# A change to a kernel

A Trainium2 kernel in raw Bass. Each change is traced through the code before it is run; then its result is given, and at the end why.

## The inputs

From the reference program:

~~~python
D_MODEL = 1024
BATCH = 1
SEQ = 512
DEPTH = 2
DEC_BATCH = 8
DEC_SEQ = 1
PAST_LEN = 2048
PAGE_SIZE = 128
N_A_LAYERS = DEPTH // 2
N_B_LAYERS = DEPTH - N_A_LAYERS
GROUP_CH = 16
N_GROUPS = D_MODEL // GROUP_CH
STATE_P = 64
DT_MIN = 0.001
DT_MAX = 0.1
N_HEADS = 16
HEAD_NOPE = 64
HEAD_ROPE = 32
HEAD_V = 64
KV_RANK = 256
Q_RANK = 384
ROPE_BASE = 10000.0
Q_BLOCK = 128
D_FF = 2816
FFN_RES = 0.5
EPS = 1e-6
NEG_BIG = -1e30
kernel_name = "yoco_s5_mla_macaron_step"
~~~

The reference program's inputs, by name, type and shape:

~~~text
x_prompt: float32 [1, 512, 1024]
x_sample: float32 [8, 1, 1024]
state_s5_re: float32 [1, 8, 64, 64]
state_s5_im: float32 [1, 8, 64, 64]
cache_ckv: float32 [160, 128, 256]
cache_kpe: float32 [160, 128, 32]
page_table: int32 [8, 16]
ffn_norm: float32 [2, 2, 1024]
ffn_w_gate: float32 [2, 2, 1024, 2816]
ffn_w_up: float32 [2, 2, 1024, 2816]
ffn_w_down: float32 [2, 2, 2816, 1024]
mix_norm: float32 [2, 1024]
s5_a_re: float32 [1, 64, 64]
s5_a_im: float32 [1, 64, 64]
s5_log_dt: float32 [1, 64]
s5_b_re: float32 [1, 64, 64, 16]
s5_b_im: float32 [1, 64, 64, 16]
s5_c_re: float32 [1, 64, 16, 64]
s5_c_im: float32 [1, 64, 16, 64]
s5_d: float32 [1, 1024]
s5_w_glu_v: float32 [1, 1024, 1024]
s5_w_glu_g: float32 [1, 1024, 1024]
mla_w_dq: float32 [1, 1024, 384]
mla_q_norm: float32 [1, 384]
mla_w_uq: float32 [1, 384, 16, 96]
mla_qn_norm: float32 [1, 64]
mla_qr_norm: float32 [1, 32]
mla_w_o: float32 [1, 1024, 1024]
kv_in_norm: float32 [1024]
kv_w_dkv: float32 [1024, 288]
kv_c_norm: float32 [256]
kv_kpe_norm: float32 [32]
kv_w_uk: float32 [256, 16, 64]
kv_w_uv: float32 [256, 16, 64]
~~~

## The kernel

This version passes the check below. Parts that the changes do not touch are left out, as marked.

~~~python
import math
from contextlib import ExitStack
import numpy as np
import concourse.bass as bass
from concourse import mybir
F32 = mybir.dt.float32
F32R = mybir.dt.float32r
I32 = mybir.dt.int32
BF16 = mybir.dt.bfloat16
ALU = mybir.AluOpType
ACT = mybir.ActivationFunctionType
AX = mybir.AxisListType
P = 128
D = 1024
KD = D // P
SEQ = 512
NB = 8
# ... lines 18 to 31 left out
QP = 4
# ... lines 33 to 36 left out
DQ = DN + DR
# ... lines 38 to 70 left out
GROUPS = ((0, 1, 2, 3), (4, 5, 6, 7), (8, 9, 10))
# ... lines 72 to 172 left out
        self.before = [max((m for m in range(n) if self.buf[m] == self.buf[n]), default=None) for n in range(self.n)]
# ... lines 174 to 195 left out
def yoco_step(nc, inp, out):
# ... lines 197 to 202 left out
    with ctx:
# ... lines 204 to 225 left out
        with ExitStack() as s:
            yo, yso = take(s, ("yo", [P, 4, D], F32), ("yso", [NB, D], F32))
# ... lines 228 to 276 left out
        ps = ctx.enter_context(nc.psum_tensor("ps", [P, 8, 512], F32))
# ... lines 278 to 303 left out
        bnat = tmpc[:, 0].rearrange("p r (n c) -> p r n c", c=GC)
        lam, lam_l, fac = prm(8, 2), prm(2, 2), prm(10, 2)
        lam_r, lam_i, fac_r, fac_i = (prm(8 + i) for i in range(4))
        hfirst = (h0[:, 0:HF, :], h0[:, HF:2 * HF, :])
        def wb(k):
            return wb2[:, :, :] if k % 3 == 2 else wba[:, k % 3]
        def plane(j):
            return bp[:, :, j, :, :].rearrange("p t r s -> p r t s")
        uv = cb[2][:, :, :].rearrange("p g r -> p (g r)")[:, 0:RT * NH * DV].rearrange("p (t m) -> p t m", t=RT)
        pb = ta[:, 0, 0:KB]
        pbT = ta[:, 1, 0:NQ * P].rearrange("p (m q) -> p m q", m=NQ)
        kbT = tb[:, 0, 0:4 * P].rearrange("p (g k) -> p g k", g=4)
        of = sq[:, 0, 0:NH // 2 * NB].rearrange("p (i b) -> p i b", b=NB)
        olat = sq[:, 1, 0:RT * NB * NH].rearrange("p (r b h) -> p r b h", r=RT, b=NB)
        ident = cst[:, C_ID:C_ID + P]
        cosT, sinT = cst[:, C_COS:C_COS + TOK], cst[:, C_SIN:C_SIN + TOK]
        w_in = [sem("w_in0"), sem("w_in1")]
        w_hi, w_lo, w_used = sem("w_hi"), sem("w_lo"), sem("w_used")
        x_in = [sem(f"x_in{j}") for j in range(5)]
        c_in, g_in, p_in, g_zero, filled = sem("c_in"), sem("g_in"), sem("p_in"), sem("g_zero"), sem("filled")
        id_in, gf_in, x_free = sem("ident_in"), sem("ffn_gain_in"), sem("x_free")
        g_tr, g_rdy, x_tr, x_upd, sq_rdy, ss_done = (sem(n) for n in ("g_tr", "g_rdy", "x_tr", "x_upd", "sq_rdy", "ss_done"))
        std_rdy, rstd_rdy, rb_rdy = sem("std_rdy"), sem("rstd_rdy"), sem("rb_rdy")
        xn_rdy, xh_rdy, xl_rdy = sem("xn_rdy"), sem("xh_rdy"), sem("xl_rdy")
        f_sig, f_g, f_u, f_t, f_h, f_hi, f_lo, g_sig = (sem(n) for n in ("f_sig", "f_g", "f_u", "f_t", "f_h", "f_hi", "f_lo", "g_sig"))
        m_zero, d_o2, t_in = sem("mla_zero"), sem("dec_o_head"), sem("trig_in")
        dch, ach, gch = sem("dch"), sem("ach"), sem("gch")
        pa, pd = sem("par_act"), sem("par_dve")
        s_in, s_s0, s_tr, s_u, s_z, s_w, s_e, s_ls, s_bb, s_bp, s_ctc, s_sb = (sem("s5_" + n) for n in (
            "in", "state_in", "tr", "u", "param_sb", "prepared", "param_ps", "lam_cols", "bb", "bp", "c_powers", "copied"))
        s_wb, s_x, s_xe, s_sc, s_sn, s_tp, s_ct, s_yp, s_ysp, s_y1, s_y2 = (sem("s5_" + n) for n in (
            "wb", "x", "x_sb", "scan", "sample", "taps_used", "ct", "y_ps", "ys_ps", "y", "y_sq"))
        s_kd, s_y3, s_y4, s_q5, s_q6, s_q7, s_fp, s_fe, s_fo = (sem("s5_" + n) for n in (
            "taps_d", "y_arg", "y_sig", "ys_out", "ys_hi", "ys_lo", "fin_ps", "fin", "fin_out"))
        k_ev, k_n, k_rot, k_rdy, k_ch, k_cl, k_op, k_oe, k_out = (sem("kv_" + n) for n in (
            "copied", "norm", "rot", "rdy", "hi", "lo", "out_ps", "out_sb", "out"))
        q_c, q_p, q_ev, q_ss, q_sd, q_rs, q_rb, q_ro, q_rot, q_rdy = (sem("q_" + n) for n in (
            "down", "tile", "copied", "ss", "std", "roots", "rb", "roped", "rot", "rdy"))
        l_in, l_tr, l_ev, l_q, l_qe, l_pe, l_s, l_rdy = (sem("lat_" + n) for n in (
            "in", "tr", "ev", "q", "q_sb", "qpe", "snew", "rdy"))
        a_k, a_ke, a_v, a_ve, a_mk, a_s, a_m, a_e, a_p, a_t, a_te, a_to, a_o, a_oh, a_ol, a_kp = (sem("att_" + n) for n in (
            "k", "k_sb", "v", "v_sb", "mask", "s", "max", "exp", "p", "tr", "tr_a", "tr_d", "o", "oh", "ol", "kpe"))
        a_qs = [sem("att_qs0"), sem("att_qs1")]
        d_in, d_kin = [sem(f"dec_in{j}") for j in range(3)], [sem(f"pool_in{j}") for j in range(3)]
        d_uv, d_pt, d_t, d_ta, d_td, d_s, d_m, d_e, d_pt2, d_pe, d_o, d_oe, d_rt, d_w, d_we, d_ws, d_wp, d_l, d_fin, d_of, d_oh, d_ol = (
            sem("dec_" + n) for n in ("uv", "pt", "tr", "tr_a", "tr_d", "s", "max", "exp", "p_tr", "p_sb", "o", "o_sb", "rows",
                                      "logw", "w", "w_norm", "w_ps", "lat_ps", "fin", "of", "oh", "ol"))
# ... lines 351 to 356 stand in the diff
        z_seed, z_p5, z_u2, z_sg, z_h = s_ctc, s_sb, s_wb, s_x, s_sc
        now = {"hi": 8, "lo": 2, "used": 4, "up": 1, "xh": 8, "xl": 1, "xf": 10, "ev": 1, "ps": 1, "ph": 1, "hh": 1, "hl": 8, "sum": 11,
               "add": 8, "seed": 8, "p5": 3, "u2": 16, "sg": 16, "h": 8, "in": (IN_0, IN_0)}
        ZB = {}
        for f_, sv_ in SEV.items():
            ZB[f_] = dict(now)
            for what, n_ in sv_.counts().items():
                now[what] = (now[what][0] + n_[0], now[what][1] + n_[1]) if what == "in" else now[what] + n_
        UPD = {"load": 0, "half": 8, "ffn00": 16, "glu": 24, "ffn01": 32, "ffn10": 40, "wo": 48, "ffn11": 56}
        SQ = {"load": 0, "ffn00": 8, "glu": 16, "ffn01": 24, "c": 32, "kp": 34, "ffn10": 35, "dq": 43, "wo": 46}
        HID = {"ffn00": 0, "ffn01": NF, "ffn10": 2 * NF, "ffn11": 3 * NF}
        NORM = {"ffn00": 1, "s5": 2, "ffn01": 3, "kv": 4, "ckv": 5, "mla": 6, "ffn11": 7}
        GEN = {"ffn00": 0, "glu": 8, "ffn01": 16, "kv": 24, "ffn10": 32, "mla": 40, "ffn11": XQ + QT}
        GAIN = {"ffn00": G_FFN[0][0], "s5": G_MIX[0], "ffn01": G_FFN[0][1], "kv": G_KV, "ffn10": G_FFN[1][0],
                "mla": G_MIX[1], "ffn11": G_FFN[1][1]}
        NEXT = {"ffn01": "kv", "ffn10": "mla"}
        XN = {"glu": 0}
        XF = {"glu": 0, "kv": KD - 1, "wo": 2 * (KD - 1)}
        LAYER = {"ffn00": (0, 0), "ffn01": (0, 1), "ffn10": (1, 0), "ffn11": (1, 1)}
        KV = at["kv"]
        DQ0, UQ0, PR0, WO0 = at["dq"], at["uq"], at["quad"], at["wo"]
        def halves(ap):
            return ap.rearrange("p (h t) -> p h t", h=2)
        def banks(b, rows=P):
            return ps[0:rows, b:b + 2, 0:HALF]
        def pieces(cuts, size=QTR):
            got = []
            for t in range(-(-TOK // size)):
                a, e = t * size, min(t * size + size, TOK)
                for n, (lo, hi) in enumerate(cuts):
                    if max(a, lo) < min(e, hi):
                        got.append((t, max(a, lo), min(e, hi), n, max(a, lo) - lo))
            return got
        HALVES, SPLIT = pieces([(0, HALF), (HALF, TOK)]), pieces([(0, SEQ), (SEQ, TOK)])
        def raw_of(name, n):
            sv = SEV[name]
            buf = rw[:, sv.load[n] % 2, :]
            if sv.kind[n][0] == "down":
                _, c, d = sv.kind[n]
                k = 2 * len(GROUPS[c])
                return buf[:, 0:k * 4 * P].rearrange("p (k m) -> p k m", k=k)[:, :, d % 4 * P:d % 4 * P + P]
            pair = buf.rearrange("p (a k m) -> p a k m", a=2, k=KD)
            if sv.kind[n][0] == "plain":
                _, f, mat = sv.kind[n]
                return pair[:, mat, :, f % 2 * P:f % 2 * P + P]
            _, p, j = sv.kind[n]
            if j in (1, 2, 5):
# ... lines 404 to 424 left out
        LAST = len(GROUPS) - 1
        def hid(name, c):
            if c == LAST and name in NEXT:
# ... lines 428 to 430 left out
        T0, T1_ = slice(0, HALF), slice(HALF, TOK)
        C_A, C_E, C_B = 4, 6, 0
        def down_bank(name, c, d):
            return 2 if d % 2 == 0 else 0 if name == "ffn11" and c == LAST else C_E
        DEC = slice(HP * (NQ - 1), P)
# ... lines 436 to 549 left out
        def _(sp):
# ... lines 551 to 590 left out
            def load_seven(name, i):
# ... lines 592 to 598 left out
                if kind[0] == "pair":
                    cols = slice(2 * kind[1] * P, 2 * (kind[1] + 1) * P)
                    for mat, w in enumerate(("ffn_w_gate", "ffn_w_up")):
                        sp.dma_start(rw[:, i % 2, 2 * D * mat:2 * D * (mat + 1)].rearrange("p (k m) -> p k m", k=KD),
                                     inp[w][l, h].rearrange("(k p) f -> p k f", p=P)[:, :, cols]).then_inc(z_in[i % 2], 16)
# ... lines 604 to 622 left out
            for t in range(KD):
                if t >= 2:
                    sp.wait_ge(s_tp, t - 1)
                for g in range(P // GC if t < 2 else P // GC // 2):
                    rows = slice(GC * g, GC * g + GC)
# ... lines 628 to 650 left out
            for j in range(2, NH // 4):
                load(UQ0 + j, (UQ0 + j) % 2, uq[:, :, j * 4 * DQ:(j + 1) * 4 * DQ], QT, 4 * DQ)
            ukd = inp["kv_w_uk"].rearrange("(t p) h d -> p t (h d)", p=P)
            uvd = inp["kv_w_uv"].rearrange("(t p) h d -> p t (h d)", p=P)
            def load_quad(q):
                n, par = PR0 + q, (PR0 + q) % 2
                sp.wait_ge(w_lo, n - 1)
                for o, src in ((0, ukd), (2 * RT, uvd)):
                    sp.dma_start(raw[par][:, o * P:(o + 2 * RT) * P].rearrange("p (t m) -> p t m", t=RT),
                                 src[:, :, 2 * q * P:2 * (q + 1) * P]).then_inc(w_in[par], 16)
            wo = inp["mla_w_o"][0].rearrange("(k p) f -> p k f", p=P)
            load_quad(0)
            load_quad(1)
            def nope_rows(i):
                for h in range(2):
                    sp.dma_start(qs[0:DN, 2 * (i % 2) + h, :], qq[DN * h:DN * h + DN, i, 0:SEQ]).then_inc(a_qs[i % 2], 16)
            def rope_rows(i):
                sp.wait_ge(q_rdy, i // 2 + 1)
                for h in range(2):
                    r0 = DN * h + DR * (i % 2)
                    sp.dma_start(qs[DN:DQ, 2 * (i % 2) + h, :], qq[r0:r0 + DR, NH // 2 + i // 2, 0:SEQ]).then_inc(a_qs[i % 2], 16)
            number, caches = page_loader(sp, d_in, range(SP_PG), range(SP_PG - 1))
            sp.wait_ge(q_ev, NQT)
            nope_rows(0)
            sp.wait_ge(q_ss, NQT)
            for j in range(4):
                sp.dma_start(kk[DN:DQ, j, :], kpT[DN:DQ, 0:SEQ]).then_inc(a_kp, 16)
            nope_rows(1)
            rope_rows(0)
            rope_rows(1)
            for i in range(2, NH // 2):
                if i % 2 == 0 and i // 2 + 1 < NH // 4:
                    load_quad(i // 2 + 1)
                elif i % 2 == 0:
                    load(WO0, WO0 % 2, wo[:, :, 0:P], KD)
                sp.wait_ge(a_s, (i - 1) * NSS)
                nope_rows(i)
                rope_rows(i)
                if i - 2 < AHEAD:
                    number(i - 2)
            load(WO0 + 1, (WO0 + 1) % 2, wo[:, :, P:2 * P], KD)
            caches()
            sp.wait_ge(d_o, NB - 2)
            sp.dma_start(uv[:, :, :], uvd).then_inc(d_uv, 16)
            for d in range(2, KD - 2):
                load(WO0 + d, (WO0 + d) % 2, wo[:, :, d * P:d * P + P], KD)
            sp.wait_ge(d_ol, 1)
            load_seven("ffn11", 0)
# ... lines 699 to 711 stand in the diff
        def _(act):
            own = Chain(act, ach)
            run = nc.scalar.activation
            act.dma_start(cst[:, 0:P], inp["consts"][:, 0:P]).then_inc(id_in, 16)
            act.dma_start(cst[:, P:C_COS], inp["consts"][:, P:C_COS]).then_inc(c_in, 16)
            act.dma_start(cst[:, C_ST:C_COLS], inp["consts"][:, C_ST:C_COLS]).then_inc(c_in, 16)
            act.dma_start(cst[0:NG, C_COS:C_COS + D], inp["consts"][0:NG, C_GRP:C_ALL]).then_inc(c_in, 16)
            for r, nm_ in enumerate(("re", "im")):
                act.dma_start(prm(r), inp[f"s5_a_{nm_}"][0]).then_inc(p_in, 16)
            act.dma_start(prm(2)[:, 0:1], inp["s5_log_dt"][0].rearrange("(g a) -> g a", a=1)).then_inc(p_in, 16)
            act.dma_start(pt[:, :], inp["page_table"].rearrange("b (g a) -> a (b g)", a=1)).then_inc(d_pt, 16)
            def hi(n, par_, width=None):
                if isinstance(n, int) and n >= total:
                    return
                size = slots.nk[n] * P if width is None else width
                act.wait_ge(w_in[par_], slots.arrived(n))
                if n >= 2:
                    act.wait_ge(w_used, n - 1)
                run(wh[par_][:, 0:size], raw[par_][:, 0:size], ACT.Copy).then_inc(w_hi, 1)
            def his(n, width=None):
                hi(n, n % 2, width)
            def his_q(n):
                act.wait_ge(w_in[n % 2], slots.arrived(n))
                act.wait_ge(w_used, n - 1)
                for part in query_cols(n % 2):
                    last = run(part(wh), part(raw, True), ACT.Copy)
                last.then_inc(w_hi, 1)
            def hi_loop(n0, i, step, size):
                par_ = n0 % 2
                act.wait_ge(w_in[par_], i * (8 * step) + slots.arrived(n0))
                act.wait_ge(w_used, i * step + (n0 - 1))
                run(wh[par_][:, 0:size], raw[par_][:, 0:size], ACT.Copy).then_inc(w_hi, 1)
            def square(tick, par_, src, upd):
                act.wait_ge(upd[0], upd[1])
                if not (isinstance(tick, int) and tick < 2):
                    act.wait_ge(ss_done, tick - 1)
                run(sq[0:src.shape[0], par_, 0:TOK], src, ACT.Square).then_inc(sq_rdy, 1)
            def std(tick, width, n):
                act.wait_ge(ss_done, tick)
                run(sd[:, 0:QTR], ps[:, 4, 0:QTR], ACT.Sqrt, bias=epsc[:, 0:1], scale=1.0 / width).then_inc(std_rdy, 1)
            def high(name, k):
                g = GAIN[name]
                run(xh[:, k, :], x[:, k, :], ACT.Copy, scale=gain[:, g + k:g + k + 1]).then_inc(xh_rdy, 1)
            def high_freed(name, stage):
                for k in range(KD - 1):
                    act.wait_ge(x_free, XF[stage] + k + 1)
                    high(name, k)
            act.wait_ge(filled, 2)
# ... lines 760 to 787 left out
            def seven(name):
# ... lines 789 to 799 left out
                for c, group in enumerate(GROUPS):
                    apart = c == LAST and name in NEXT
                    for p in group:
# ... lines 803 to 823 left out
                            continue
                        g, u = gbuf(p), ubufs(p)
                        seven_hi(name, n0 + 2)
                        if r == 0:
                            act.wait_ge(z_used, Z["used"] + sv.done[n0 - 1])
                            act.wait_ge(z_ph, Z["ph"] + 2)
                            hidden_hi(0, 0)
                            operand(O_B22, 4)
                            operand(O_T4, 5)
                        for mat in range(2):
                            act.wait_ge(z_used, Z["used"] + sv.done[n0] - 1 + mat)
                            if r == 0:
                                act.wait_ge(z_ev, Z["ev"] + 4 * PLAIN - 1)
                            else:
                                act.wait_ge(z_h, Z["h"] + 3 * r)
                            run(ps[:, C_B + mat, T0], ps[:, C_A + mat, T0], ACT.Copy).then_inc(z_seed, 1)
                        if apart and p == group[-1]:
                            hidden_hi(p - 2, c)
                        seven_hi(name, n0 + 3)
                        if r == 0:
                            act.wait_ge(z_ph, Z["ph"] + 4)
                            hidden_hi(1, 0)
                        elif p > group[0] and not apart:
                            hidden_hi(p - 1, c)
                        for mat in range(2):
                            act.wait_ge(z_used, Z["used"] + sv.done[n0 + 1] - 1 + mat)
                            if mat == 0:
                                act.wait_ge(z_hl, Z["hl"] + 2 * (p - 1))
                            run(u[:, 1, :] if mat else g[:, 1, T1_], ps[:, C_E + mat, T0], ACT.Copy).then_inc(z_p5, 1)
                        seven_hi(name, n0 + 4)
                        if apart and p == group[-1]:
                            hidden_hi(p - 1, c)
                        for mat in range(2):
                            act.wait_ge(z_used, Z["used"] + sv.done[n0 + 2] - 1 + mat)
                            run(u[:, 0, :] if mat else g[:, 0, T1_], ps[:, C_B + mat, T0], ACT.Copy).then_inc(z_u2, 1)
                        seven_hi(name, n0 + 5)
                        act.wait_ge(z_used, Z["used"] + sv.done[n0 + 3] - 1)
                        run(g[:, 0, T0], ps[:, C_A, T0], ACT.Silu).then_inc(z_sg, 1)
                        seven_hi(name, n0 + 6)
                        seven_hi(name, n0 + 7)
                        seven_hi(name, n0 + 8)
                        act.wait_ge(z_add, Z["add"] + 4 * r + 3)
                        run(g[:, :, T1_], g[:, :, T1_], ACT.Silu).then_inc(z_sg, 1)
                        act.wait_ge(z_used, Z["used"] + sv.done[n0 + 6] - 1)
                        run(g[:, 1, T0], ps[:, C_B, T0], ACT.Silu, scale=-1.0).then_inc(z_sg, 1)
                    act.wait_ge(z_h, Z["h"] + 3 * (rounds(group[-1]) + 1))
                    hidden_hi(group[-1], c)
# ... lines 871 to 876 stand in the diff
                                his(AFTER[name])
                            act.wait_ge(x_upd, UPD[name] + d + 1)
                            high(NEXT[name], d)
                            square(SQ[name] + d, (SQ[name] + d) % 2, x[:, d, :], (x_upd, UPD[name] + d + 1))
                if name == "ffn10":
                    act.wait_ge(z_lo, Z["lo"] + sv.start[group[-1]] + 6)
# ... lines 883 to 888 stand in the diff
                run(sd[:, QTR:2 * QTR], ps[:, 5, 0:QTR], ACT.Sqrt, bias=epsc[:, 0:1], scale=1.0 / DR).then_inc(std_rdy, 1)
            def kv_out():
                act.wait_ge(k_op, 1)
                run(cko[:, :, 0:R], ps[:, 6:8, :].rearrange("p b (t r) -> p (b t) r", t=2), ACT.Copy)
                run(cko[:, :, R:R + DR], ps[:, 4, 0:4 * DR].rearrange("p (t r) -> p t r", t=4), ACT.Copy)
                run(cks[:, :], ps[0:NB, 5, 0:R + DR], ACT.Copy).then_inc(k_oe, 1)
            def ffn_first():
                std(SQ["load"] + KD, D, 5)
                his(2)
                act.wait_ge(pd, 1)
                run(prm(5), prm(3), ACT.Exp)
                run(prm(18), prm(10), ACT.Sin)
                run(prm(19), prm(17), ACT.Sin).then_inc(pa, 1)
                for half in range(2):
                    for f in range(HF * half, HF * half + HF):
                        n = 2 * f + KD * half
                        if n > 0:
                            his(n + 2)
                        act.wait_ge(f_g, f + 1)
                        run(tb[:, f % 2, :], ta[:, f % 2, :], ACT.Sigmoid).then_inc(f_sig, 1)
                        his(n + 3)
                        act.wait_ge(f_h, f + 1)
                        run(h0[:, f - HF * half, :], ta[:, f % 2, :], ACT.Copy).then_inc(f_hi, 1)
                        if f == 3:
                            param_rows()
                    for d in range(KD):
                        n = 2 * HF * (half + 1) + KD * half + d
                        if half == 0 or d < KD - 1:
                            his(n + 2)
                        if half == 0 and d == 3:
                            c_columns()
                        if half == 1:
                            square(SQ["ffn00"] + d, (SQ["ffn00"] + d) % 2, x[:, d, :], (x_upd, UPD["ffn00"] + d + 1))
                std(SQ["ffn00"] + KD, D, 5)
            def param_rows():
                act.wait_ge(s_e, 1)
                for dst, b_ in ((lamc[:, :, :, :], 4), (plane(6), 6)):
                    last = run(dst, ps[:, b_:b_ + 2, :].rearrange("p b (t r s) -> p r (b t) s", r=2, s=NS), ACT.Copy)
                last.then_inc(s_z, 1)
            def c_columns():
                act.wait_ge(s_e, 3)
                act.wait_ge(s_w, W_LAM)
                for h in range(2):
                    for r in range(2):
                        src = ps[0:NS, 4 + 2 * r:6 + 2 * r, :].rearrange("p b (n h c) -> p (b n) h c", h=2, c=GC)
                        last = run(c0[NS * h:NS * h + NS, r, :, :], src[:, :, h, :], ACT.Copy, scale=-1.0 if r else 1.0)
                last.then_inc(s_z, 1)
# ... lines 936 to 973 left out
            def out_matrices(t):
                act.wait_ge(s_ct, CT_0 if t == 2 else CT[t - 1])
                act.wait_ge(s_yp, t - 1)
                for h in range(2):
                    rows = slice(NS * h, NS * h + NS)
# ... lines 979 to 989 left out
            def sigmoid(t):
                act.wait_ge(s_y3, t + 2)
# ... lines 992 to 1001 left out
            act.wait_ge(s_y3, 1)
# ... lines 1003 to 1223 left out
        def _(dve):
            own = Chain(dve, dch)
            V = nc.vector
            tt, stt, ts, copy = V.tensor_tensor, V.scalar_tensor_tensor, V.tensor_scalar, V.tensor_copy
# ... lines 1228 to 1248 left out
            def rms(n, dst=rstd, cols=QTR):
                dve.wait_ge(std_rdy, n)
                V.reciprocal(dst[:, 0:cols], sd[:, 0:cols]).then_inc(rstd_rdy, 1)
            def rms_row(name, meanwhile=None):
# ... lines 1253 to 1256 left out
                own(copy(halves(rbc[:, :]), banks(6)))
# ... lines 1258 to 1262 left out
            own(copy(x[:, :, SEQ:TOK], ps[:, 5, 0:KD * NB].rearrange("p (k b) -> p k b", b=NB)))
            for k in range(KD):
                dve.wait_ge(x_tr, k + 2)
                copy(x[:, k, 0:SEQ], ps[:, (2, 3, 6, 7)[k % 4], :]).then_inc(x_upd, 1)
                if k == 1:
                    dve.wait_ge(g_tr, 1)
                    copy(gain[:, 0:32], ps[:, 0, 0:32]).then_inc(g_rdy, 1)
# ... lines 1270 to 1298 left out
            own(copy(gain[:, 32:G_ROWS], ps[:, 5, 32:G_ROWS]))
# ... lines 1300 to 1305 left out
            def seven(name):
# ... lines 1307 to 1373 left out
                for c, group in enumerate(GROUPS):
                    apart = c == LAST and name in NEXT
                    for p in group:
# ... lines 1377 to 1422 left out
                        if apart and p == group[-1]:
# ... lines 1424 to 1433 left out
                        dve.wait_ge(z_sg, Z["sg"] + 3 * r + 1)
                        dve.wait_ge(z_used, Z["used"] + sv.done[n0 + 3])
                        tt(g[:, 0, T0], ps[:, C_A + 1, T0], g[:, 0, T0], ALU.mult).then_inc(z_h, 1)
                        ahead(n0 + 4)
                        seven_lo(name, n0 + 6)
                        behind = r == 0 or p > group[0] and (not apart or p == group[-1])
                        for mat in range(2):
                            fifth = u[:, 1, :] if mat else g[:, 1, T1_]
                            dve.wait_ge(z_used, Z["used"] + sv.done[n0 + 4] - 1 + mat)
                            dve.wait_ge(z_p5, Z["p5"] + 2 * r + 1 + mat)
                            stt(fifth, ps[:, C_B + mat, T0], -1.0, fifth, ALU.mult, ALU.subtract).then_inc(z_add, 1)
                        seven_lo(name, n0 + 7)
                        if behind:
                            hidden_lo(p - 1, c, 0)
                        for mat in range(2):
                            second = u[:, 0, :] if mat else g[:, 0, T1_]
                            dve.wait_ge(z_used, Z["used"] + sv.done[n0 + 5] - 1 + mat)
                            dve.wait_ge(z_u2, Z["u2"] + 2 * r + 1 + mat)
                            tt(second, second, ps[:, C_E + mat, T0], ALU.add).then_inc(z_add, 1)
                        seven_lo(name, n0 + 8)
                        if behind:
                            hidden_lo(p - 1, c, 1)
                    left_over(group[-1])
                    for half in range(2):
                        hidden_lo(group[-1], c, half)
                    for d in range(KD):
                        n, bank = sv.down[c] + d, down_bank(name, c, d)
                        seven_lo(name, n + 2)
                        ahead(n)
                        if apart and d >= 2:
                            if d >= 3:
                                dve.wait_ge(ss_done, SQ[name] + d - 2)
                            add_squares(SQ[name] + d - 1)
                        xd = halves(x[:, d, :])
                        dve.wait_ge(z_used, Z["used"] + sv.done[n])
                        done = stt(xd, banks(bank), 0.5, xd, ALU.mult, ALU.add)
                        if c < LAST:
                            done.then_inc(z_up, 1)
                            continue
                        done.then_inc(x_upd, 1)
                        if apart and d == KD - 2:
                            los(AFTER[name])
                        if apart:
                            dve.wait_ge(x_upd, UPD[name] + d + 1)
                            low(NEXT[name], d, GEN[NEXT[name]] + d)
                        elif d >= 1:
                            seven_result(d - 1)
                if not apart:
# ... lines 1482 to 1489 stand in the diff
                    stt(halves(cT[:, k, :]), halves(ckf[:, k, :]), gain[:, G_C + k:G_C + k + 1], banks(6), ALU.mult, ALU.mult)
                stt(halves(kw[:, 0, :]), halves(kpf[:, :]), gain[:, G_KPE:G_KPE + 1], banks(4), ALU.mult, ALU.mult).then_inc(k_n, 1)
            def kv_rope():
                dve.wait_ge(k_n, 1)
                dve.wait_ge(t_in, 16)
                tt(kw[:, 1, :], kw[:, 0, :], cosT, ALU.mult)
                dve.wait_ge(k_rot, 1)
                own(tt(halves(kw[:, 2, :]), halves(sinT), banks(4), ALU.mult))
                tt(kpT[:, :], kw[:, 1, :], kw[:, 2, :], ALU.add).then_inc(k_rdy, 1)
            def ffn_first():
                rms_row("ffn00", lambda: los(2))
                for half in range(2):
                    for f in range(HF * half, HF * half + HF):
                        n, j = 2 * f + KD * half, f % 2
                        dve.wait_ge(w_used, n + 1)
                        tt(halves(ta[:, j, :]), banks(0), halves(rbc[:, :]), ALU.mult).then_inc(f_g, 1)
                        if n > 0:
                            los(n + 2)
                        dve.wait_ge(w_used, n + 2)
                        tt(halves(sq[:, j, :]), banks(2), halves(rbc[:, :]), ALU.mult).then_inc(f_u, 1)
                        dve.wait_ge(f_sig, f + 1)
                        tt(ta[:, j, :], ta[:, j, :], tb[:, j, :], ALU.mult).then_inc(f_t, 1)
                        dve.wait_ge(f_t, f + 1)
                        tt(ta[:, j, :], ta[:, j, :], sq[:, j, :], ALU.mult).then_inc(f_h, 1)
                        los(n + 3)
                        dve.wait_ge(f_hi, f + 1)
                        tt(h0[:, HF + f - HF * half, :], ta[:, j, :], h0[:, f - HF * half, :], ALU.subtract).then_inc(f_lo, 1)
                        if 1 <= f - HF < L:
                            input_power(f - HF)
                    for d in range(KD):
                        n = 2 * HF * (half + 1) + KD * half + d
                        if half == 0 and d == 0:
                            lambda_columns()
                            input_matrix()
                        xd = halves(x[:, d, :])
                        dve.wait_ge(w_used, n + 1)
                        stt(xd, banks(2 * (d % 2)), 0.5, xd, ALU.mult, ALU.add).then_inc(x_upd, 1)
                        if half == 0 or d < KD - 1:
                            los(n + 2)
                        if half == 1 and d < L - 1:
                            output_power(d + 1, tmpc[:, 0], tmpc[:, 1])
            def lambda_columns():
                dve.wait_ge(s_e, 2)
                for w in range(3):
                    for h in range(2):
                        for c, r, sign in ((0, 0, 1.0), (1, 1, 1.0), (2, 1, -1.0), (3, 0, 1.0)):
                            first = (2 * w + r) * NG + h
                            if w < 2 or c < 2:
# ... lines 1538 to 1601 left out
            def argument(t):
                dve.wait_ge(s_y2, t + 2)
                stt(tb[:, t % 2, 0:SEQ], tb[:, t % 2, 0:SEQ], 1.0, ps[:, Y_BANK[t], :], ALU.add, ALU.mult).then_inc(s_y3, 1)
# ... lines 1605 to 1610 left out
            def first_tiles(step):
# ... lines 1612 to 1615 left out
                elif step == 1:
                    dve.wait_ge(s_y2, 1)
                    stt(ysb, ysb, 1.0, ysa, ALU.add, ALU.mult).then_inc(s_y3, 1)
# ... lines 1619 to 1725 left out
            def values(q, part):
# ... lines 1727 to 1733 left out
                copy(vv[:, q % 2, 2 * part:2 * part + 2, :], ps[:, bank, :].rearrange("p (t m) -> p t m", t=2)).then_inc(a_ve, 1)
# ... lines 1735 to 1745 left out
            for k in range(4):
                for h in range(4):
                    last = copy(qpe[DR * k:DR * k + DR, :, k, Q_POS[h]:NH:4], qq[DR * h:DR * h + DR, NH // 2:NQT, SEQ:TOK].rearrange("p g b -> p b g"))
# ... lines 1749 to 1769 left out
            def probs(i, f):
# ... lines 1771 to 1776 left out
                copy(pT[:, h, c:c + w], ps[:, 4 + f % 2, 0:w]).then_inc(a_to, 1)
# ... lines 1778 to 1786 left out
            def turned(b, q):
# ... lines 1788 to 1790 left out
                copy(cbT[:, q // 4, (q % 4) * 512:(q % 4) * 512 + 512], ps[:, (0, 1, 7)[(b * 9 + q) % 3], :]).then_inc(d_td, 1)
# ... lines 1792 to 1823 left out
            for b in range(NB):
# ... lines 1825 to 1835 left out
                copy(pbT[:, :, :], ps[:, 4, :].rearrange("p (m q) -> p m q", m=NQ)).then_inc(d_pe, 1)
# ... lines 1837 to 1845 left out
            copy(mrow[:, :, :], ps[0:NB, 7, 0:P].rearrange("p (q h) -> p q h", q=NQ))
            own(copy(lrow[:, :, :], ps[0:NB, 7, P:2 * P].rearrange("p (q h) -> p q h", q=NQ)))
# ... lines 1848 to 1862 left out
            own(copy(nwt[:, :, :], ps[:, 7, NB * HP:2 * NB * HP].rearrange("p (b h) -> p b h", b=NB)))
# ... lines 1864 to 1874 left out
            for h in range(2):
                last = copy(of[DV * h:DV * h + DV, :, :],
# ... lines 1877 to 1901 left out
        def _(pe):
# ... lines 1903 to 1955 left out
                input_turns(k)
                if k == 1:
                    pe.wait_ge(gf_in, 16)
                    turn(ps[:, 0, 0:32], grow[0:32, :], 32).then_inc(g_tr, 1)
            pe.wait_ge(filled, 2)
            def dense(name, n, bank, k, src, first, last):
                h_, l_ = src
                cols = slice(k * P, k * P + P)
                for m, (w, srcs) in enumerate(((slot_h(name, n), (h_, l_)), (slot_l(name, n), (h_,)))):
                    for half in range(2):
                        for s, src_ in enumerate(srcs):
                            got = mm(ps[:, bank + half, T0], w[:, cols], src_[:, k, half * HALF:half * HALF + HALF],
                                     start=first and m == 0 and s == 0, stop=last and m == 1)
                return got
            def seven(name):
                sv, Z, U, S = SEV[name], ZB[name], UPD[name], SQ.get(name)
                last = {"ffn01": SQ["glu"], "ffn11": SQ["wo"]}.get(name)
                def plain(f, mat, ready=None, each=None):
                    n = 2 * f + mat
                    pe.wait_ge(z_lo, Z["lo"] + n + 1)
                    for k in range(KD):
                        if ready is not None:
                            pe.wait_ge(ready[0], ready[1] + k + 1)
                        got = dense(name, n, 2 * mat, k, (xh, xl), k == 0, k == KD - 1)
                        if each is not None and k < KD - 1:
                            each(k)
                    got.then_inc(z_used, 1)
                def seventh(p, j, mat, bank, first):
                    n = sv.start[p] + j
                    for k in range(4):
                        cols = slice((4 * mat + k) * P, (4 * mat + k + 1) * P)
                        for m, (w, srcs) in enumerate(((slot_h(name, n), (xoh, xol)), (slot_l(name, n), (xoh,)))):
                            for s, src in enumerate(srcs):
                                got = mm(ps[:, bank + mat, T0], w[:, cols], src[:, j, k, :],
                                         start=first and k == 0 and m == 0 and s == 0, stop=k == 3 and m == 1, skip_group_check=True)
                    got.then_inc(z_used, 1)
                def down(c, d):
                    n, bank = sv.down[c] + d, down_bank(name, c, d)
                    k_n = 2 * len(GROUPS[c])
                    pe.wait_ge(z_lo, Z["lo"] + n + 1)
                    for k in range(k_n):
                        if d == 0:
                            pe.wait_ge(z_hl, Z["hl"] + 2 * GROUPS[c][0] + k + 1)
                        got = dense(name, n, bank, k, hid(name, c), k == 0, k == k_n - 1)
                        if k == 2 and c == LAST and name == "ffn11" and d >= 1:
                            result(d - 1)
                    got.then_inc(z_used, 1)
                def result(d):
# ... lines 2004 to 2009 stand in the diff
                def first_tiles():
                    if name == "ffn10":
                        pe.wait_ge(k_ev, 1)
                        plain(0, 0, (xl_rdy, GEN[name]))
                        kv_sums()
                        pe.wait_ge(k_ev, 2)
                        plain(0, 1)
                        kv_spread()
                        pe.wait_ge(z_ev, Z["ev"] + 1)
                        plain(1, 0)
                        kv_rotate()
                        pe.wait_ge(z_ev, Z["ev"] + 2)
                        plain(1, 1)
                        kv_turn()
                    else:
                        pe.wait_ge(x_upd, {"ffn01": UPD["glu"], "ffn11": UPD["wo"]}[name] + KD - 1)
                        plain(0, 0, (xl_rdy, GEN[name]))
                        sums(last + KD - 1, (last + KD - 1) % 2, False)
                        plain(0, 1, each=spread_at(name))
                        pe.wait_ge(z_ev, Z["ev"] + 1)
                        plain(1, 0)
                        pe.wait_ge(z_ev, Z["ev"] + 2)
                        plain(1, 1)
                    for f in range(2, 2 * PLAIN):
                        pe.wait_ge(z_ev, Z["ev"] + 2 * f - 1)
                        plain(f, 0)
                        pe.wait_ge(z_ev, Z["ev"] + 2 * f)
                        plain(f, 1)
                first_tiles()
                for c, group in enumerate(GROUPS):
                    for p in group:
                        if p < PLAIN:
                            continue
                        n0, r = sv.start[p], rounds(p)
                        for j, (bank, first) in enumerate(((C_A, True), (C_E, True), (C_B, False), (C_A, False), (C_B, False), (C_E, False), (C_B, False))):
                            pe.wait_ge(z_lo, Z["lo"] + n0 + j + 1)
                            if r == 0:
                                pe.wait_ge(z_xl, Z["xl"] + j + 1)
                                if j == 0 and name == "ffn10":
                                    pe.wait_ge(k_oe, 1)
                            for mat in range(2):
                                if j == 0 and r > 0:
                                    pe.wait_ge(z_h if mat else z_sg, Z["h" if mat else "sg"] + 3 * r - 2)
                                elif j == 1 and r > 0:
                                    pe.wait_ge(z_add, Z["add"] + 4 * r - 1 + mat)
                                    if p == group[0]:
                                        pe.wait_ge(z_up, Z["up"] + KD * c)
# ... lines 2057 to 2065 left out
                    for d in range(KD):
# ... lines 2067 to 2072 left out
                        elif d >= 2 and c < LAST:
# ... lines 2074 to 2080 left out
                else:
                    result(KD - 1)
# ... lines 2083 to 2202 left out
            def tap_products(t):
# ... lines 2204 to 2208 left out
                for r in range(2):
                    for q in range(QP):
                        cols, n = slice(32 * q, 32 * q + 32), QP * t + q
                        mm(ps[cols, t // 4, c:c + GC], be[r][:, t, cols], c0[:, r, n, :],
                           start=r == 0, stop=r == 1, skip_group_check=True)
                for r in range(2):
                    for q in range(QP):
                        cols, n = slice(32 * q, 32 * q + 32), QP * t + q
                        got = mm(ps[cols, t // 4, c + GC:c + L * GC], be[r][:, t, cols],
# ... lines 2218 to 2226 left out
            for t in range(KD):
# ... lines 2228 to 2235 left out
                for r in range(2):
                    k = 2 * t + r
                    pe.wait_ge(s_wb, k + 1)
                    for i in range(L):
                        for q in range(QP):
                            rows = slice(32 * q, 32 * q + 32)
                            mm(ps[:, QP * (t % 2) + q, r * XW:r * XW + NCH], wb(k)[rows, L - 1 - i, :], u[rows, t, i * NCH:(i + 1) * NCH],
                               start=i == 0, stop=i == L - 1, skip_group_check=True)
                    for q in range(QP):
                        rows = slice(32 * q, 32 * q + 32)
# ... lines 2246 to 2260 left out
            def from_states(t):
                pe.wait_ge(s_ct, CT[t])
                pe.wait_ge(s_sc, t + 1)
                for i in range(L):
                    for r in range(2):
                        for q in range(QP):
                            cols = slice(32 * q, 32 * q + 32)
                            got = mm(ps[cols, Y_BANK[t], i * NCH:i * NCH + NCH].rearrange("p (b m) -> p b m", m=NBK), ct[:, t % 2, i, r, cols],
                                     xs[:, r, QP * t + q, :, 0:NB8].rearrange("p m b -> p b m"), start=False, stop=i == L - 1 and r == 1, skip_group_check=True)
                got.then_inc(s_yp, 1)
            def sample():
# ... lines 2272 to 2274 left out
                for t in range(KD):
                    for r in range(2):
                        for q in range(QP):
                            cols = slice(32 * q, 32 * q + 32)
                            got = mm(ps[cols, 7, NB * t:NB * t + NB], ct0[:, r, t, cols], sn[:, r, QP * t + q, :],
# ... lines 2280 to 2336 left out
            def query(i):
# ... lines 2338 to 2343 left out
                for k in range(QT):
                    if i == 0:
                        pe.wait_ge(xl_rdy, XQ + k + 1)
                    for o, (w, srcs) in enumerate(((wh, (cqh, cql)), (wl, (cqh,)))):
                        cols = w[n % 2][:, k * 4 * DQ + m * P:k * 4 * DQ + m * P + P]
                        for half in range(2):
                            for s, src in enumerate(srcs):
                                got = mm(ps[:, 2 * (i % 2) + half, 0:HALF], cols, src[:, k, half * HALF:half * HALF + HALF],
# ... lines 2352 to 2407 left out
            def values(q, part):
# ... lines 2409 to 2411 left out
                for t in range(2):
                    rows = slice((2 * part + t) * P, (2 * part + t + 1) * P)
# ... lines 2414 to 2652 left out
        def _(pool):
# ... lines 2654 to 2707 left out
            for r in range(2):
                for h in range(2):
                    rows = slice(NS * h, NS * h + NS)
# ... lines 2711 to 2750 left out
            def out_matrices(t):
                if t >= 2:
                    pool.wait_ge(s_yp, t - 1)
                for h in range(2):
                    rows = slice(NS * h, NS * h + NS)
# ... lines 2756 to 2769 left out
            for h in range(2):
                rows = slice(NS * h, NS * h + NS)
# ... lines 2772 to 2785 left out
            def tap_blocks(t):
                pool.wait_ge(s_tp, t - 1)
                for g in range(P // GC // 2, P // GC):
                    rows = slice(GC * g, GC * g + GC)
# ... lines 2790 to 2826 left out
~~~

## The check

Each version is built for the chip and then run in the instruction-level simulator with its race detector on. The run must end, and the outputs must be finite and agree with the reference within bounds. A version can fail by a data race, a semaphore race, a deadlock, NaN or inf, wrong values, a read of memory that it has not written, or a refusal by the build. The simulator fills memory that was never written with NaN and refuses most reads of bytes that still belong to an earlier tile. The race detector takes semaphore waits and drains, with what follows from them, as order. Queue order serves between TensorE's matmuls and transposes, except in the row-tile case below; on another engine it does not order a compute instruction's write after an earlier compute instruction's read, whatever the distance. It also counts as data races, when nothing orders them, two engines on one PSUM bank and 32-partition quadrant, reads included; two matmuls from different row tiles of one tiling mode into one bank and quadrant; and two Pool instructions in which different Q7 cores both read or both write the same 16 partitions, the cores being counted from each operand's start partition. A wait on an engine's compute instruction covers its earlier compute instructions. Most reads of SBUF or PSUM bytes last written under another tensor's name are refused, padding included.

## Change 1, to the kernel above

~~~diff
--- before.py
+++ after.py
@@ -351,6 +351,7 @@
         s_kp, KP_ALL = d_kin[0:2], 3 * 16 * (P // GC // 2)
         s_kb = [sem("s5_taps_blocks0"), sem("s5_taps_blocks1")]
         y_tr, y_sb, y_out = sem("y_tr"), sem("y_sb"), sem("y_out")
+        y_sa, YA_0 = s_y3, 9
         z_in, IN_0 = x_in[0:2], 16
         z_hi, z_lo, z_used, z_up, z_xh, z_xl, z_xf = s_u, s_z, s_w, s_y1, s_yp, s_ysp, s_ct
         z_ev, z_ps, z_ph, z_hh, z_hl, z_sum, z_add = s_ls, s_bb, s_bp, s_sn, s_tp, s_e, s_xe
@@ -699,13 +700,17 @@
             for d in range(KD - 2, KD):
                 load(WO0 + d, (WO0 + d) % 2, wo[:, :, d * P:d * P + P], KD)
             loads_seven("ffn11", 1)
-            sp.wait_ge(y_sb, KD // 2)
-            sp.dma_start(out[0][0].rearrange("(t p) d -> p t d", p=P)[:, :, 0:512], yo[:, :, 0:512]).then_inc(y_out, 16)
-            sp.dma_start(out[1][:, 0, 0:512], yso[:, 0:512]).then_inc(y_out, 16)
-            sp.wait_ge(y_sb, KD)
-            sp.dma_start(out[0][0].rearrange("(t p) d -> p t d", p=P)[:, :, 512:1024], yo[:, :, 512:1024]).then_inc(y_out, 16)
-            sp.dma_start(out[1][:, 0, 512:1024], yso[:, 512:1024]).then_inc(y_out, 16)
-            sp.wait_ge(y_out, 64)
+            for d0, d1 in ((0, 4), (4, 6), (6, 7), (7, 8)):
+                sp.wait_ge(y_sb, d1)
+                sp.wait_ge(y_sa, YA_0 + d1)
+                cols = slice(d0 * P, d1 * P)
+                sp.dma_start(out[0][0].rearrange("(t p) d -> p t d", p=P)[:, :, cols], yo[:, :, cols]).then_inc(y_out, 16)
+                if d1 in (4, 7):
+                    cols = slice(0 if d1 == 4 else 4 * P, d1 * P)
+                    sp.dma_start(out[1][:, 0, cols], yso[:, cols]).then_inc(y_out, 16)
+                elif d1 == KD:
+                    sp.dma_start(out[1][:, 0, cols], yso[:, cols]).then_inc(y_out, 16)
+            sp.wait_ge(y_out, 16 * 7)
             sp.wait_ge(k_out, 64)
             sp.wait_ge(s_fo, 96)
         @block.scalar
@@ -871,6 +876,8 @@
                     for d in range(KD):
                         n = sv.down[c] + d
                         seven_hi(name, n + 2)
+                        if c == LAST and not apart and d >= 1:
+                            result(d - 1)
                         if apart:
                             if d == KD - 2:
                                 act.wait_ge(z_used, Z["used"] + sv.done[n])
@@ -883,6 +890,11 @@
                     act.dma_start(cst[:, C_COS:C_ST], inp["consts"][:, C_COS:C_ST]).then_inc(t_in, 16)
                 if name in NEXT:
                     act.wait_ge(z_used, Z["used"] + sv.done[-1])
+                else:
+                    result(KD - 1)
+            def result(d):
+                act.wait_ge(y_tr, d + 1)
+                run(yso[:, d * P:d * P + P], ps[0:NB, 5 + 2 * (d % 2), 0:P], ACT.Copy).then_inc(y_sa, 1)
             def kv_std():
                 act.wait_ge(ss_done, SQ["kp"] + 1)
                 run(sd[:, 0:QTR], ps[:, 4, 0:QTR], ACT.Sqrt, bias=epsc[:, 0:1], scale=1.0 / R)
@@ -1482,8 +1494,7 @@
                     seven_result(KD - 1)
             def seven_result(d):
                 dve.wait_ge(y_tr, d + 1)
-                copy(yo[:, :, d * P:d * P + P], ps[:, 4 + 2 * (d % 2), :].rearrange("p (t m) -> p t m", t=4))
-                copy(yso[:, d * P:d * P + P], ps[0:NB, 5 + 2 * (d % 2), 0:P]).then_inc(y_sb, 1)
+                copy(yo[:, :, d * P:d * P + P], ps[:, 4 + 2 * (d % 2), :].rearrange("p (t m) -> p t m", t=4)).then_inc(y_sb, 1)
             def kv_norm():
                 dve.wait_ge(rb_rdy, NORM["ckv"])
                 for k in range(RT):
@@ -2004,6 +2015,7 @@
                     pe.wait_ge(x_upd, U + d + 1)
                     if d >= 2:
                         pe.wait_ge(y_sb, d - 1)
+                        pe.wait_ge(y_sa, YA_0 + d - 1)
                     for t in range(4):
                         turn(ps[:, 4 + 2 * (d % 2), t * P:t * P + P], x[:, d, t * P:t * P + P])
                     turn(ps[0:NB, 5 + 2 * (d % 2), 0:P], x[:, d, SEQ:TOK]).then_inc(y_tr, 1)
~~~

### Trace

1. Hunks in order.
 - Names: `y_sa, YA_0 = s_y3, 9` reuses the semaphore `s5_y_arg` with base 9.
 - Sync engine: two output chunks become four, over `yo` and `yso`. The waits are on `y_sb` and `y_sa`, and the final wait on `y_out` becomes 112.
 - Scalar engine, `seven`: `result(d - 1)` is added in the last down loop.
 - Scalar engine, tail: an `else: result(KD - 1)` branch is added. The new `result` copies PSUM bank 5 or 7, rows 0:8, to `yso` and increments `y_sa`.
 - Vector engine, `seven_result`: the `yso` copy is dropped, and `y_sb` moves to the `yo` copy.
 - Tensor engine, `result`: an extra wait on `y_sa` is added for d >= 2.

2. Is 9 the right base for `s_y3`? The printed increments are `argument(t)`, which waits `s_y2 >= t + 2`, and step 1 of `first_tiles`, which waits `s_y2 >= 1` for the sample rows. Eight tiles plus one sample give 9. The readers agree: `act.wait_ge(s_y3, 1)` serves the sample, and `sigmoid(t)` waits `s_y3 >= t + 2`, which is 9 for t = 7. The call loops are left out, but wait values and increments match at 9.

3. Is `s_y3` also one of the `z_` aliases? The printed lists use s_u, s_z, s_w, s_y1, s_yp, s_ysp, s_ct, s_ls, s_bb, s_bp, s_sn, s_tp, s_e, s_xe, s_ctc, s_sb, s_wb, s_x and s_sc. `s_y3` is absent, so no feed-forward count moves it.

4. Could a wait on `s_y3` be met by increments of either engine? The Vector engine's nine come in the S5 stage. The Scalar engine itself waits for 9 in `sigmoid(7)` before it reaches `ffn11`, so its own increments follow all nine. The new waits run from 9 + 1 on the Tensor engine and from 13 on the sync engine, above anything the S5 stage can produce. The waits of 1 to 9 lie in the S5 stage, on which every later stage depends. This closes.

5. Which calls of `seven` reach `result`? `NEXT` holds ffn01 and ffn10, so for them `apart` is true at c = LAST and the tail takes the `if name in NEXT` branch. Only ffn11 takes `c == LAST and not apart` and the `else`. It calls result(0) to result(6) at d = 1..7, then result(7), which is eight increments and a final `y_sa` of 17. The last sync wait is 9 + 8 = 17.

6. Deadlock, first trip. At d = 1 the Scalar engine issues `seven_hi(name, n + 2)` and then waits `y_tr >= 1`. The Tensor engine gives that in `down(LAST, 1)` at k == 2 through `result(0)`, which waits `x_upd >= U + 1`. The Vector engine's stt for d = 0 gives this after `seven_lo` of n + 2 of that trip, whose high part was issued at the Scalar engine's d = 0. Nothing here needs a later Scalar instruction.

7. Middle trip, d = 4. The Scalar engine waits `y_tr >= 4`, from `down(LAST, 4)`, `result(3)`. That waits `y_sb >= 2` and `y_sa >= 11`, so Scalar results 0 and 1, issued at d = 1 and d = 2. It also needs `z_lo` for that slot, whose high part the Scalar engine issued at d = 2. At d = 3 the Vector engine needs only the high part of the slot after next, issued at the start of the Scalar engine's d = 3, before its `result(2)`.

8. Could `seven_hi` at d = 4 wait for `down` 4 to end, its body being left out? Even then, `down` 4 contains only `result(3)`, which needs Scalar results up to 1. No cycle follows. Last trip: `result(KD - 1)` on the Tensor engine needs `y_sa >= 15`, results 0 to 5, all issued by the Scalar engine's d = 6. Its own result(6) needs `y_tr >= 7` from `down` 7, and result(7) needs 8. The chain ends.

9. PSUM banks. `turn` writes banks 4 and 5 for even d, 6 and 7 for odd d. The Vector engine now reads 4 or 6, the Scalar engine 5 or 7, so the two readers never share a bank. The Trainium skill's PSUM page counts two reading engines on one bank and quadrant as a collision, and that is avoided. Down products in ffn11's last group use `down_bank` 2 or 0, hence banks 0 to 3.

10. Is a bank rewritten while the Scalar engine reads it? Turn 2 writes banks 4 and 5 after `y_sb >= 1` and `y_sa >= 10`, so after both readers of d = 0. Turn 7 needs `y_sb >= 6` and `y_sa >= 15`, so results up to 5, which used banks 6 and 7. The dropped wait implied by the old single `y_sb` is replaced on both sides. The Scalar read follows `y_tr`, attached to the last turn, which is the one that writes bank 5 or 7; matmuls complete in order by the Trainium skill's TensorE page.

11. Is the new writer of `yso` ordered after older users of those bytes? `take` allocates `yo` and `yso` in their own stack, so other tensors may share the space; those lines are left out. The wait on `y_tr` carries the Tensor engine's history, and through `x_upd` that of the Vector engine up to stt d, including its waits on the Scalar engine's high parts. That is the Vector engine's earlier ordering minus the part between stt d and stt d + 1. Operands live through the down loop remain needed to d = 7, so they could not have overlapped `yso` before either. No unordered access shows in print.

12. Operand legality: a Scalar-engine Copy reads fp32 PSUM at partitions 0:8 and writes fp32 SBUF at partitions 0:8, 128 columns. Reads of PSUM by ScalarE are allowed. `result` is defined in the same function body as `seven`, before the calls made later.

13. Output DMAs. The `yo` columns are 0:512, 512:768, 768:896 and 896:1024, complete. For `yso`: d1 = 4 gives 0:512; d1 = 6 none; d1 = 7 gives 512:896; d1 = 8 keeps cols 896:1024. The tensor is covered exactly once. DMA count is 2 + 1 + 2 + 2 = 7, and 16 * 7 = 112 equals the final wait.

14. Do these reads meet their writers? Chunk 512:896 of `yso` needs results 4 to 6, and `y_sa >= 16` means 0 to 6 done. Chunk 512:768 of `yo` needs `y_sb >= 6`, now attached to the `yo` copy itself. Later copies write disjoint columns. Only the full sum of `y_out` is awaited.

15. Weighing: counts, banks, chunks and the wait cycles all close. The riskiest new access is the Scalar engine's read of bank 5 or 7 and its rewrite by the next turn of that parity, closed by `pe.wait_ge(y_sa, YA_0 + d - 1)`. Residual doubt lies in the unprinted users of `s_y3` and of the bytes under `yso`. The forecast is a pass.

Verdict before the run: it passes the check (chance of passing: 88 in 100).

### Result

The version passed the check. It also gave the right result on a Trainium2 chip.

## Why change 1 passed

A near version failed with a data race:

~~~text
PsumBankConflict: PSUM bank conflict (core 0): DVE READ(ps) and the earlier Activation READ(ps) both use PSUM bank 4, partitions 0-31, and nothing orders them: the earlier instruction is Activation instruction #1227 and engine DVE is only synchronized with Activation instructions through #1226.
Prior Instruction I-4745 : ACT Activation wait:S[y_tr]>=1 out=[dt.float32@yo_set+2048:[[4096, 128], [1024, 2], [1, 128]]] in=[dt.float32@ps_set+2304:[[4096, 128], [1, 256]], 0, 1, 0] func=ActivationFunctionType.Copy 
[cut]
~~~

From that version to this one:

~~~diff
--- before.py
+++ after.py
@@ -895,5 +895,4 @@
             def result(d):
                 act.wait_ge(y_tr, d + 1)
-                run(yo[:, 2:4, d * P:d * P + P], ps[:, 4 + 2 * (d % 2), 2 * P:4 * P].rearrange("p (t m) -> p t m", t=2), ACT.Copy)
                 run(yso[:, d * P:d * P + P], ps[0:NB, 5 + 2 * (d % 2), 0:P], ACT.Copy).then_inc(y_sa, 1)
             def kv_std():
@@ -1496,5 +1495,5 @@
             def seven_result(d):
                 dve.wait_ge(y_tr, d + 1)
-                copy(yo[:, 0:2, d * P:d * P + P], ps[:, 4 + 2 * (d % 2), 0:2 * P].rearrange("p (t m) -> p t m", t=2)).then_inc(y_sb, 1)
+                copy(yo[:, :, d * P:d * P + P], ps[:, 4 + 2 * (d % 2), :].rearrange("p (t m) -> p t m", t=4)).then_inc(y_sb, 1)
             def kv_norm():
                 dve.wait_ge(rb_rdy, NORM["ckv"])
~~~

The most fragile place is the evacuation of the final turns, now shared by two engines that both wait only on `y_tr >= d + 1`. Nothing orders Vector against Scalar there, so their PSUM banks must differ.

In this version `copy(yo[:, :, d * P:d * P + P], ps[:, 4 + 2 * (d % 2), :]...)` reads bank 4 or 6, while `run(yso[...], ps[0:NB, 5 + 2 * (d % 2), 0:P], ACT.Copy)` reads bank 5 or 7.

The near version also gave Scalar columns 256:512 of `4 + 2 * (d % 2)`, leaving Vector 0:256. Its message names Vector's read and Scalar's I-4745, with `ps_set+2304`, which is 4 * 512 + 256: bank 4, partitions 0-31. The columns are disjoint, yet it is a conflict. The rule stands in the check and in the Trainium skill's PSUM page: two engines on one bank and 32-partition quadrant collide, reads included. The two differing lines return the whole bank to Vector.

Reuse of a bank pair is guarded by `pe.wait_ge(y_sb, d - 1)` together with `pe.wait_ge(y_sa, YA_0 + d - 1)`: turn 2 waits for 1 and 10. Base 9 fits eight S5 tiles plus the sample, and the sync waits reach 8 and 17.

The trace in hindsight. The forecast was right. Step 9 decided it: Vector on banks 4 or 6, Scalar on 5 or 7, with the reads-included rule applied; step 10 closed the rewrite by the next turn of that parity. The counts recompute: `y_sa` ends at 9 + 8 = 17, turn 7 waits for 15, and seven DMAs give 112. Steps 2 and 4 rested on left-out call loops for the nine `s_y3` increments, step 8 on the unprinted body of `seven_hi`, and step 11 on a guess about what shares bytes with `yso`. The pass in the simulator settles those doubts for the checker; the correct chip result is a separate fact and proves no ordering by itself.

To carry over. When PSUM evacuation is split between Vector and Scalar on one semaphore, check that the two reads fall in different banks or quadrants, since disjoint columns of one bank still conflict; then check that the next writer of the banks waits for both readers.
